# A change to a kernel

A Trainium2 kernel in raw Bass. Each change is traced through the code before it is run; then its result is given, and at the end why.

## The inputs

From the reference program:

~~~python
D_MODEL = 1024
BATCH = 1
SEQ = 256
DEPTH = 1
RET_HEADS = 4
RET_HEAD_DIM = D_MODEL // 2 // RET_HEADS
RET_WIDTH = RET_HEADS * RET_HEAD_DIM
RET_CHUNK = 128
DN_HEADS = 4
DN_HEAD_DIM = D_MODEL // 2 // DN_HEADS
DN_WIDTH = DN_HEADS * DN_HEAD_DIM
DN_CHUNK = 64
CONV_WIDTH = 4
ROPE_THETA = 10000.0
N_GROUPS = 4
EXPERTS_PER_GROUP = 8
N_EXPERTS = N_GROUPS * EXPERTS_PER_GROUP
TOP_K = 2
D_EXPERT = D_MODEL // 2
N_MOD = 6
NORM_EPS = 1e-6
IN_COLS = 4 * RET_WIDTH + 4 * DN_WIDTH + 2 * DN_HEADS
N_MIXERS = 4
EPS = 1e-6
POOL_WINDOWS = (2, 4, 8, 16)
POOL_GROUP = D_MODEL // len(POOL_WINDOWS)
S5_GROUP = 16
S5_GROUPS = D_MODEL // S5_GROUP
S5_STATE = 64
S5_DT_MIN = 1e-3
S5_DT_MAX = 1e-1
LRU_WIDTH = D_MODEL
LRU_BLOCKS = 4
LRU_BLOCK = LRU_WIDTH // LRU_BLOCKS
LRU_CONV = 4
LRU_C = 8.0
SB_HEADS = 16
SB_HEAD_DIM = D_MODEL // SB_HEADS
SB_Q_BLOCK = 128
FFN_HIDDEN = 2816
FFN_CONV = 3
_drawn_inputs = setup_inputs
def setup_inputs(seed=0):
    out = dict(first_inputs(seed))
    for name, value in second_inputs(seed + 1).items():
        if name != "x":
            out[name + "_2"] = value
    return out
def setup_inputs(seed=0):
    import zlib
    import numpy as np
    out = dict(_drawn_inputs(seed))
    spreads = {}
    factors = {'norm1_w': 3.449,
     'dn_norm_w': 4.595,
     'norm2_w': 3.37,
     'b_group': 23.52,
     'b_expert': 4.678,
     'final_norm_w': 102.77,
     'norm_mix_g_2': 74.585,
     'norm_ffn_g_2': 17.694,
     'pool_b_2': 123.33,
     'ffn_conv_b_2': 34.54}
    for name, (base, spread) in spreads.items():
        noise = np.random.default_rng([zlib.crc32(name.encode()), seed]).standard_normal(out[name].shape)
        drawn = base * np.exp(spread * noise) if base else spread * noise
        out[name] = __import__('jax').numpy.asarray(drawn.astype(out[name].dtype))
    for name, factor in factors.items():
        out[name] = (out[name] * factor).astype(out[name].dtype)
    return out
~~~

## The kernel

This version passes the check below. Parts that the changes do not touch are left out, as marked.

~~~python
from contextlib import ExitStack
import numpy as np
import concourse.bass as bass
from concourse import mybir
ALU = mybir.AluOpType
ACT = mybir.ActivationFunctionType
AX = mybir.AxisListType.X
F32 = mybir.dt.float32
F32R = mybir.dt.float32r
I32 = mybir.dt.int32
U32 = mybir.dt.uint32
R = 4
SLOTS = 64
NBLK = 256 // SLOTS
NE = 32
SPARE = 9999.0
MIDDLE = NE // 2
SMALL_LOADS = 12 * 16
WINDOWS = (2, 4, 8, 16)
class Tally:
    def __init__(self, sem):
        self.sem, self.n, self.at = sem, 0, {}
    def up(self, *name):
        self.n += 1
        if name:
            self.at[name] = self.n
        return self.sem, 1
    def now(self):
        return self.sem, self.n
    def of(self, *name):
        return self.sem, self.at[name]
# ... lines 32 to 39 left out
    def take(self, name, keep):
        while self.turn % 8 in self.kept:
            self.turn += 1
        b = self.turn % 8
        self.turn += 1
        self.count[b] += 1
        self.at[name] = (b, self.count[b])
        if keep:
            self.kept.add(b)
        return b, self.count[b]
class Slots:
    def __init__(self):
        self.count, self.at, self.before, self.inside = {}, {}, {}, {}
    def place(self, name, s, transfers=1):
        self.count[s] = self.count.get(s, 0) + transfers
        self.before[name] = self.inside.get(s)
        self.inside[s] = name
        self.at[name] = (s, self.count[s])
class Route:
    def __init__(self, sem, p, jobs, done, bank_free, banks):
        self.p, self.jobs = p, jobs
        self.mm = done
        self.high_rows, self.low_rows, self.spread_ready = (sem(p + n) for n in ("high_rows", "low_rows", "spread_ready"))
        self.picked, self.silu_done = sem(p + "picked"), sem(p + "silu_done")
        self.bank_free, self.banks = bank_free, banks
    def drained(self, *name):
        b, k = self.banks.at[name]
        return self.bank_free[b], k
def weights_after(i):
    if i == NE - 2:
        return (NE - 1,)
    return (i + 2,) if i + 2 < NE - 1 else ()
def constants():
    p = np.arange(128)
    out = {}
    out["ident"] = np.eye(128)
# ... lines 76 to 84 stand in the diff
        same = (p[:, None] // (2 * b)) == (p[None, :] // (2 * b))
        masks.append(same & ((p[:, None] // b) % 2 == 0) & ((p[None, :] // b) % 2 == 1))
    out["masks"] = np.concatenate(masks, axis=1) * 1.0
# ... lines 88 to 90 left out
    for h in range(4):
        lg = np.log1p(-(2.0 ** (-5.0 - h)))
        dec.append(np.where(rel >= 0, np.exp(lg * np.maximum(rel, 0)), 0.0) * 128.0 ** -0.5)
# ... lines 94 to 98 left out
    out["places"] = np.tile((np.arange(128) % SLOTS)[None], (128, 1))
# ... lines 100 to 102 left out
def late_constants():
# ... lines 104 to 106 left out
    for w in WINDOWS:
# ... lines 108 to 110 left out
        own = np.where((u - (s + 128) >= 0) & (u - (s + 128) < w), 1.0 / w, 0.0) - (u == s + 128)
# ... lines 112 to 119 left out
def program(nc, I, out):
    where, n_const = layout()
    ctx = ExitStack()
    with ctx:
        def sb(name, shape, dt=F32):
            return ctx.enter_context(nc.sbuf_tensor(name, shape, dt))
        def sem(name):
            return ctx.enter_context(nc.semaphore(name))
# ... lines 128 to 134 left out
        X = sb("X", [128, 2, 1024])
        with ExitStack() as room_g:
            gates = room_g.enter_context(nc.sbuf_tensor("gates", [128, 2, 1024], F32))
# ... lines 138 to 141 left out
        S = sb("S", [128, 3250])
        posi = sb("posi", [128, 2], I32)
        row_of, gate_of = sb("row_of", [128, 128]), sb("gate_of", [128, 128])
        flag_i = sb("flag_i", [128, 1], I32)
        room_a = ctx.enter_context(ExitStack())
        def sa(name, shape):
            return room_a.enter_context(nc.sbuf_tensor(name, shape, F32))
        arena = sa("arena", [128, 3, 4096])
        proj = sa("proj", [128, 5, 2, 512])
# ... lines 151 to 153 left out
        with ExitStack() as room_h:
            hT = room_h.enter_context(nc.sbuf_tensor("hT", [128, 8, 256], F32))
        hTr = room_a.enter_context(nc.sbuf_tensor("hT_r", [128, 8, 256], F32R))
        CB = sa("consts2", [128, n_const - 258])
# ... lines 158 to 165 left out
        held_r = nc.dram_tensor("held_r", (128, 1280), F32, kind="Internal").ap()
        PS = [ctx.enter_context(nc.psum_tensor(f"ps{i}", [128, 512], F32)) for i in range(8)]
        def cst(name):
            a, n = where[name]
            return C[:, a:a + n] if a < 258 else CB[:, a - 258:a - 258 + n]
# ... lines 171 to 200 left out
        ident, incl, strict, ones = cst("ident"), cst("incl"), cst("strict"), cst("ones")
        eps, sel, half = cst("eps"), cst("sel"), cst("nhalf")
        masks = cst("masks").rearrange("p (l i) -> p l i", l=7)
# ... lines 204 to 215 left out
        VBT = qkv[:, 8:12, :].rearrange("p a b -> p (a b)").rearrange(by_heads, n=2, h=4)
        SQ = MX[:, :, :].rearrange("p n (a t) -> p (n a) t", t=256)
        WT = proj[:, 0:2, :, :].rearrange("p a n c -> p (a n c)")[:, 0:1536].rearrange("p (h c) -> p h c", h=4)
# ... lines 219 to 226 stand in the diff
        ss, rr = small(16), small(16)
        tms = [[small(8) for _ in range(3)] for _ in range(2)]
        cols, ccol = small(56), small(8)
# ... lines 230 to 249 left out
        def segment(seg, n):
            return proj[:, seg, n, :].rearrange(heads4, h=4)
# ... lines 252 to 258 stand in the diff
        pr, es, es2 = ws(2, 4, 8), ws(2, 8), ws(2, 8)
        m1, oh1, sc_1, m2_1 = ws(2, 1), ws(2, 8), ws(2, 8), ws(2, 1)
# ... lines 261 to 264 left out
        SM, slot, cnt = ws(2, 32), ws(2, 2), ws(1)
        pps, place_of = [ws(2, 32), ws(2, 32)], ws(2, 32)
        Q = [KT[:, i, :] for i in range(4)]
# ... lines 268 to 274 stand in the diff
        HD = [flat_p[0:SLOTS, 3072 + 512 * i:3584 + 512 * i] for i in range(2)]
        HTe = [flat_p[:, 4096 + 256 * i:4352 + 256 * i].rearrange("p (c s) -> p c s", c=4) for i in range(2)]
        SL = [RQ[0:SLOTS, 2 * i:2 * i + 2, :].rearrange("p a b -> p (a b)") for i in range(2)]
        YG = RQ[:, 6:8, :].rearrange("p a b -> p (a b)")
        SPREAD = [RQr[:, 4 + i, :] for i in range(2)]
# ... lines 280 to 294 left out
        mm, vd, ad, gd = (Tally(sem(n)) for n in ("matmuls_done", "vector_done", "scalar_done", "gpsimd_done"))
        bank_free = [sem(f"bank_free{b}") for b in range(8)]
        banks = Banks()
        slots = [ring[:, i, :] for i in range(R)] + [arena[:, i, :] for i in range(3)]
        slot_full = [sem(f"slot_full{s}") for s in range(R + 3)]
        half_full = [sem(f"half_full{s}") for s in range(R + 3)]
        units = Slots()
        HIGH = 3
        for name, s in ((("ada", 0), 0), (("ada", 1), 1), (("ada", 2), 2), (("ada", 3), HIGH), (("dn", 1), R + 1), (("dn", 0), R),
                        (("dn", 2), 0), (("proj", 2), 1), (("proj", 0), 2), (("proj", 1), 0), (("ada", 4), 1), (("ada", 5), 2),
                        (("ada", 6), 0), (("ada", 7), 1), (("proj", 3), 2), (("ada", 10), 0), (("ada", 8), 1), (("ada", 9), 0),
                        (("proj", 4), 2), (("ada", 11), 1), (("wo", 0), 0), (("wo", 1), 1)):
            units.place(name, s)
        units.inside[HIGH] = ("high",)
        phase_a = dict(units.count)
        parts = [(kind, i, half) for kind, i in (("proj", 2), ("proj", 0), ("proj", 1), ("proj", 3), ("proj", 4))
                 for half in range(2)] + [("wo", j, half) for half in range(2) for j in range(2)]
        def part_views(s):
            kind, i, half = parts[s]
            slot, cs = units.at[kind, i][0], slice(2048 * half, 2048 * half + 2048)
            high = ring_r[:, HIGH, 2048 * (s % 2):2048 * (s % 2) + 2048]
# ... lines 316 to 329 stand in the diff
        def filled(name):
            s, k = units.at[name]
            return slot_full[s], 16 * k
        def filled_half(name):
            s, k = units.at[name]
            return half_full[s], 16 * (k - phase_a.get(s, 0))
        def drained(*name):
            b, k = banks.at[name]
            return bank_free[b], k
        (const_in, stacks_in, mods_in, consts2_in, x_in, early_in, small_in, finals_in, ffn_gain_in,
         stored) = (sem(n) for n in ("const_in", "stacks_in", "mods_in", "consts2_in", "x_in", "early_in", "small_in",
                                     "finals_in", "ffn_gain_in", "stored"))
        ada_half = sem("ada_half")
        crep_ready, rows_ready, qk_ready, vn_ready, dn_rows, x1_ready = (
            sem(n) for n in ("crep_ready", "rows_ready", "qk_ready", "vn_ready", "dn_rows", "x1_ready"))
        chosen, places_ready, ffn_rows, split_ready, act_ready = (
            sem(n) for n in ("chosen", "places_ready", "ffn_rows", "split_ready", "act_ready"))
        silu_c, qkv_act, qk_squared, softplus_step, qk_exp, exp_decay, head_sq = (
            sem(n) for n in ("silu_c", "qkv_act", "qk_squared", "softplus_step", "qk_exp", "exp_decay", "head_sq"))
        gate_exp, second_sq, mix_rows, w_high, tap_ready, act_high = (
            sem(n) for n in ("gate_exp", "second_sq", "mix_rows", "w_high", "tap_ready", "act_high"))
        pow_ready, gate_rows, decay_ready, masked_ready, rotated, ret_rows, z_weighted, angles = (
            sem(n) for n in ("pow_ready", "gate_rows", "decay_ready", "masked_ready", "rotated", "ret_rows",
                             "z_weighted", "angles"))
        ab_zeroed, chunk_ready_a, chunk_ready_v = sem("ab_zeroed"), sem("chunk_ready_a"), sem("chunk_ready_v")
        rows_made, gated, router_scaled, h2_rows = (sem(n) for n in ("rows_made", "gated", "router_scaled", "h2_rows"))
        overflow_known, shares_ready = sem("overflow_known"), sem("shares_ready")
        split_high, split_low, rows_high, rows_low, mixed_high, gate2_in = (
            sem(n) for n in ("split_high", "split_low", "rows_high", "rows_low", "mixed_high", "gate2_in"))
        first_sq, third_sq, weighted_half, pool_scaled = (sem(n) for n in ("first_sq", "third_sq", "weighted_half", "pool_scaled"))
        main = Route(sem, "", [(e, 0) for e in range(NE)], mm, bank_free, banks)
        more = Route(sem, "more_", [(e, blk) for e in range(NE) for blk in range(1, NBLK)],
                     Tally(sem("more_matmuls_done")), [sem(f"more_bank_free{b}") for b in range(8)], Banks())
        more_full, more_used = [sem(f"more_full{i}") for i in range(3)], {}
        more_vd = Tally(sem("more_vector_done"))
        spilled, restored = sem("spilled"), sem("restored")
        more_places_ready, more_shares_ready = sem("more_places_ready"), sem("more_shares_ready")
        def tensor_program(pe):
            def take(*name, keep=False):
                b, k = banks.take(name, keep)
                if k > 1:
                    pe.wait_ge(bank_free[b], k - 1)
                return PS[b]
            def turn_over(n):
                b = banks.next()
                if banks.count[b]:
                    pe.wait_ge(bank_free[b], banks.count[b])
                for _ in range(n):
                    pe.matmul(PS[b][:, 0:256], ident, C[:, 0:256], start=True, stop=True)
# ... lines 379 to 410 left out
            def gate_total(j, src):
                ps = take("total", j)
                pe.wait_ge(*drained("ada", j))
                pe.matmul(ps[:, :], sel, src, start=True, stop=True).then_inc(*mm.up("total", j))
# ... lines 415 to 430 left out
            pe.transpose(ps[:, 0:56], stacks[0:56, 0, :], ident[0:56, 0:56]).then_inc(*mm.up("cols"))
# ... lines 432 to 527 left out
            def scores(h):
# ... lines 529 to 536 left out
            def retained(n):
                ps = take("ret", n)
                if n == 0:
# ... lines 540 to 544 left out
                    pe.wait_ge(*drained("proj", 2, 1))
# ... lines 546 to 569 left out
            for n in range(2):
                pe.wait_ge(masked_ready, n + 1)
# ... lines 572 to 574 left out
            for level in range(1, 7):
                L2 = LT[level % 2]
                for n in range(2):
                    pe.wait_ge(masked_ready, 2 * level + n + 1)
# ... lines 579 to 647 left out
            def w_out(n, j, g):
# ... lines 649 to 655 left out
                i = four_chunks(wo[n, j], s, n, 2, final=(g == 1))
                if g:
                    i.then_inc(*mm.up("wo", n, j))
# ... lines 659 to 661 left out
            turn_mixed(1, 0)
            wo = {(n, j): take("wo", n, j, keep=True) for n in range(2) for j in range(2)}
            for j in range(2):
# ... lines 665 to 670 stand in the diff
            def turn_x1(n):
                pe.wait_ge(x1_ready, n + 1)
                for g in range(2):
                    four_turned(("x1_turned", n, g), lambda c: eights(X[:, n, :], 4 * g + c))
            def logits(n):
                ps = take("logits", n)
                if n == 0:
                    pe.wait_ge(router_scaled, 1)
                pe.wait_ge(*drained("x1_turned", n, 0))
                pe.wait_ge(*drained("x1_turned", n, 1))
                for k in range(8):
                    i = pe.matmul(ps[:, 0:36], hT[:, k, tok(n)], WRS[:, k, :], start=(k == 0), stop=(k == 7))
                i.then_inc(*mm.up("logits", n))
# ... lines 684 to 691 left out
                              start=(k == 0), stop=(k == 7))
            i.then_inc(*mm.up("rb"))
            logits(0)
# ... lines 695 to 701 stand in the diff
            pe.matmul(ps[:, 32:64], ones, SM[:, 0, :], start=True, stop=False)
            pe.matmul(ps[:, 32:64], strict, SM[:, 1, :], start=False, stop=True).then_inc(*mm.up("rank"))
            ps = take("sizes")
            pe.matmul(ps[:, 0:32], ones, SM[:, 0, :], start=True, stop=False)
            pe.matmul(ps[:, 0:32], ones, SM[:, 1, :], start=False, stop=True).then_inc(*mm.up("sizes"))
            def places():
                ps = take("places", 0)
                for i in range(4):
                    pe.wait_ge(places_ready, i + 1)
                    pe.matmul(ps[:, 0:NE], Q[i], flat[i // 2][:, i % 2, :], start=(i == 0),
                              stop=(i == 3)).then_inc(*mm.up("places", 0, i))
            def shares():
                ps = take("shares", 0)
                for i in range(4):
                    pe.wait_ge(shares_ready, i + 1)
                    pe.matmul(ps[:, 0:NE], Q[i], flat[i // 2][:, i % 2, :], start=(i == 0),
                              stop=(i == 3)).then_inc(*mm.up("shares", 0, i))
            def more_lists(blk):
                for name, ready in (("places", more_places_ready), ("shares", more_shares_ready)):
# ... lines 721 to 723 left out
                    for i in range(4):
                        pe.wait_ge(ready, 4 * (blk - 1) + i + 1)
                        pe.matmul(PS[b][:, 0:NE], Q[i], flat[i // 2][:, i % 2, :], start=(i == 0),
                                  stop=(i == 3)).then_inc(*more.mm.up(name, blk, i))
            def aside():
# ... lines 729 to 739 stand in the diff
                with pe.If(some > 0):
                    for b in range(8):
# ... lines 742 to 746 left out
                    tensor_experts(pe, more, acc, len(more.jobs), None, None, None, None)
                    for b in range(8):
# ... lines 749 to 759 stand in the diff
            full = (more_full[s], 16 * (i + 1))
            return ring[:, s, :].rearrange("p (a b) -> p a b", b=1024 if kind == "w2" else 512), full, full
        def tensor_experts(pe, E, acc, high, aside, before_first, behind_first, middle):
            def take(*name, keep=False):
                b, k = E.banks.take(name, keep)
                if k > 1:
                    pe.wait_ge(E.bank_free[b], k - 1)
                return PS[b]
            def picks(p):
                if E is main and p == 0:
# ... lines 770 to 779 left out
            def up(i):
                u1, half1, full1 = expert_weights(E, "w1", i)
                u3, half3, full3 = expert_weights(E, "w3", i)
                ps = take("up", i)
                for k in range(8):
                    if k % 4 == 0:
                        pe.wait_ge(*E.drained("pick", i // 2, k // 4))
                        pe.wait_ge(*(half1 if k == 0 else full1))
                    pe.matmul(ps[0:SLOTS, :], XTe[i % 2][:, k, :], u1[:, k, :], start=(k == 0), stop=(k == 7))
                    if k % 4 == 0:
                        pe.wait_ge(*(half3 if k == 0 else full3))
                    t = pe.matmul(ps[64:64 + SLOTS, :], XTe[i % 2][:, k, :], u3[:, k, :], start=(k == 0), stop=(k == 7))
                    if k == 3:
                        t.then_inc(*E.mm.up("up_half", i))
                t.then_inc(*E.mm.up("up", i))
            def turn_h(i):
# ... lines 796 to 798 left out
                for c in range(4):
                    t = pe.transpose(ps[:, c * SLOTS:(c + 1) * SLOTS], src[:, c, :], ident[0:SLOTS, 0:SLOTS])
                t.then_inc(*E.mm.up("turn_h", i))
            def down(i):
                u2, half2, full2 = expert_weights(E, "w2", i)
                ps = take("down", i)
                pe.wait_ge(*E.drained("turn_h", i))
# ... lines 806 to 823 stand in the diff
                for n in range(2):
                    for j in range(2):
                        t = pe.matmul(acc[2 * n + j][:, :], SPREAD[i % 2][:, tok(n)], YB[i % 2][:, j, :], start=False, stop=final)
                        if final:
                            t.then_inc(*mm.up("x2", n, j))
# ... lines 829 to 856 left out
        def tensor_last(pe, take, turn_over):
# ... lines 858 to 861 left out
            pe.wait_ge(*filled(("mixer",)))
# ... lines 863 to 919 left out
            for a in range(2):
                for k in range(8):
                    i = pe.matmul(pss[a][:, 0:256], wl[:, k, a, :], HH[:, k, :], start=False, stop=(k == 7))
                i.then_inc(*mm.up("fin", 0, a))
            for h in range(1, 22):
                wh, wl = in_weights(h)
                for a in range(2):
# ... lines 927 to 931 left out
                    i.then_inc(*mm.up("fin", h, a))
            acc = [take("out", a) for a in range(4)]
# ... lines 934 to 949 left out
        def vector_program(ve):
            pow_at = [0]
            def full(*name):
                ve.wait_ge(*mm.of(*name))
                return PS[banks.at[name][0]]
            def free(*name):
                return bank_free[banks.at[name][0]], 1
# ... lines 957 to 974 left out
            def gate_total(j):
                g = gates[:, j // 6, 512 * (j % 2):512 * (j % 2) + 512]
                ve.tensor_tensor(g, full("total", j)[:, :], g, ALU.add).then_inc(*free("total", j))
# ... lines 978 to 1068 left out
            def scores(h):
                ps = full("scores", h)
                if h == 0:
                    ve.wait_ge(*mm.of("rq", 1, 1))
                ve.tensor_tensor(WT[:, h, 0:256], ps[:, 0:256], dec_r[:, h, :], ALU.mult)
                ve.tensor_tensor(WT[:, h, 256:384], ps[:, 256:384], dec_r[:, h, 0:128],
                                 ALU.mult).then_inc(*free("scores", h))
# ... lines 1076 to 1078 left out
            def head_sums(turn, n, junk):
                ve.wait_ge(head_sq, turn)
                ve.tensor_reduce(ss[:, 4 * n + 4:4 * n + 8], junk, AX, ALU.add).then_inc(*vd.up("head_sum", turn))
# ... lines 1082 to 1087 left out
            for n in range(2):
                ve.wait_ge(masked_ready, n + 1)
# ... lines 1090 to 1162 left out
            mixed_low(1, 1)
            ve.wait_ge(*drained("columns", 4))
            ve.scalar_tensor_tensor(modc[:, 3, :], modc[:, 3, :], 1.0, gain[:, 1, :], ALU.add,
# ... lines 1166 to 1171 stand in the diff
                ve.tensor_tensor(part_[:, j, :], ps[:, :], gates[:, 0, 512 * j:512 * j + 512], ALU.mult).then_inc(*free("wo", n, j))
                ve.wait_ge(*drained("wo", n, j))
                ve.tensor_tensor(X[:, n, 512 * j:512 * j + 512], X[:, n, 512 * j:512 * j + 512], part_[:, j, :],
# ... lines 1175 to 1178 left out
            def copy_x1(n):
                ps = full("x1_turned", n, 1)
                ve.tensor_copy(hT[:, 4:8, tok(n)], ps[:, :].rearrange("p (c t) -> p c t", c=4)).then_inc(*free("x1_turned", n, 1))
# ... lines 1182 to 1190 left out
            for n in range(2):
                ve.scalar_tensor_tensor(L[:, n, :], full("logits", n)[:, 0:36], rr[:, n:n + 1], rb, ALU.mult, ALU.add).then_inc(*free("logits", n))
            ve.wait_ge(*drained("logits", 0))
            ve.wait_ge(*drained("logits", 1))
            def first_max(v, k, rev, m, oh, sc, m2_):
                ve.tensor_reduce(m[:, :, 0], v, AX, ALU.max).then_inc(*vd.up())
# ... lines 1197 to 1201 left out
                ve.tensor_reduce(m2_[:, :, 0], sc, AX, ALU.max).then_inc(*vd.up())
# ... lines 1203 to 1208 left out
            ve.tensor_reduce(es, pr.rearrange("p n g e -> p n e g"), AX, ALU.add).then_inc(*vd.up())
# ... lines 1210 to 1222 left out
            for i in range(2):
                vector_pick(ve, main, i)
# ... lines 1225 to 1227 left out
            ve.tensor_reduce(slot[:, 0, :], pps[0], AX, ALU.add).then_inc(*vd.up())
            ve.wait_ge(*drained("rank"))
            ve.tensor_reduce(slot[:, 1, :], pps[1], AX, ALU.add).then_inc(*vd.up())
            def places():
                ve.wait_ge(*vd.now())
                for i in range(4):
# ... lines 1234 to 1239 stand in the diff
            def of_block(to, blk):
                return to[:, :].rearrange("p (e b) -> p e b", b=NBLK)[:, :, blk]
            def share_masks():
                ve.wait_ge(*vd.now())
                for i in range(4):
                    k, n = i // 2, i % 2
                    ve.wait_ge(*mm.of("places", 0, i))
                    ve.tensor_scalar(Q[i], cst("places"), slot[:, k, n:n + 1], gate[:, k, n:n + 1], ALU.is_equal,
                                     ALU.mult).then_inc(shares_ready, 1)
            def shares():
                ve.wait_ge(*mm.of("shares", 0, 3))
                ve.tensor_copy(of_block(gate_of, 0), PS[banks.at["shares", 0][0]][:, 0:NE]).then_inc(*free("shares", 0))
            def more_lists(blk):
                ve.wait_ge(*(more_vd.now() if blk > 1 else vd.now()))
                ve.tensor_scalar(slot, slot, -float(SLOTS), None, ALU.add).then_inc(*more_vd.up())
                ve.wait_ge(*more_vd.now())
                for i in range(4):
                    k, n = i // 2, i % 2
                    ve.wait_ge(*(more.mm.of("shares", blk - 1, i) if blk > 1 else mm.of("shares", 0, i)))
                    ve.tensor_scalar(Q[i], cst("places"), slot[:, k, n:n + 1], cst("ids")[:, i:i + 1], ALU.is_equal,
                                     ALU.mult).then_inc(more_places_ready, 1)
                ve.wait_ge(*more.mm.of("places", blk, 3))
                b = more.banks.at["places", blk][0]
                ve.tensor_scalar(of_block(row_of, blk), PS[b][:, 0:NE], SPARE, None, ALU.add).then_inc(more.bank_free[b], 1)
                for i in range(4):
                    k, n = i // 2, i % 2
                    ve.tensor_scalar(Q[i], cst("places"), slot[:, k, n:n + 1], gate[:, k, n:n + 1], ALU.is_equal,
                                     ALU.mult).then_inc(more_shares_ready, 1)
                ve.wait_ge(*more.mm.of("shares", blk, 3))
# ... lines 1269 to 1275 stand in the diff
                ve.tensor_tensor(e2, m2, m1, ALU.subtract).then_inc(*vd.up("e2"))
                ve.wait_ge(gate_exp, 2)
                ve.tensor_reduce(zs[:, :, 0], eg, AX, ALU.add).then_inc(*vd.up())
# ... lines 1279 to 1284 left out
                ve.wait_ge(*vd.now())
                ve.tensor_tensor(gate[:, 1, :], gate[:, 0, :], e2[:, :, 0], ALU.mult).then_inc(*vd.up())
# ... lines 1287 to 1300 stand in the diff
                ve.wait_ge(finals_in, 48)
                ve.tensor_tensor(v_pb, v_pb, v_psc, ALU.mult).then_inc(*vd.up("bias_scaled"))
            def middle():
                ve.wait_ge(overflow_known, 1)
                some = ve.value_load(flag_i[0:1, 0:1], min_val=0, max_val=1)
                with ve.If(some > 0):
# ... lines 1307 to 1309 left out
                    ve.wait_ge(*more.drained("shares", NBLK - 1))
# ... lines 1311 to 1322 left out
        def vector_experts(ve, E, end, aside, places, gate_values, behind_first, middle):
            def full(*name):
                ve.wait_ge(*E.mm.of(*name))
                return PS[E.banks.at[name][0]]
            def free(*name):
                return E.bank_free[E.banks.at[name][0]], 1
            def up(i):
                ps = full("up", i)
                ve.wait_ge(E.silu_done, i + 1)
                if i > 1:
                    ve.wait_ge(*E.mm.of("turn_h", i - 2))
                ve.tensor_tensor(HD[i % 2], SL[i % 2], ps[64:64 + SLOTS, :], ALU.mult).then_inc(*free("up", i))
            def turn_h(i):
                ps = full("turn_h", i)
                if i > 1:
                    ve.wait_ge(*E.mm.of("down", i - 2))
                ve.tensor_copy(HTe[i % 2], ps[:, 0:4 * SLOTS].rearrange("p (c s) -> p c s", c=4)).then_inc(*free("turn_h", i))
            def gated_rows(i):
# ... lines 1341 to 1343 left out
                ve.tensor_scalar(SPREAD[i % 2], rows, row_of[:, col:col + 1], None, ALU.is_equal).then_inc(E.spread_ready, 1)
# ... lines 1345 to 1347 left out
                ve.scalar_tensor_tensor(YG, ps[:, :], gate_of[:, col:col + 1], g2x, ALU.mult, ALU.mult).then_inc(*free("down", i))
            def low_part(i):
                for j in range(2):
                    own, other = slice(64 * j, 64 * j + 64), slice(64 - 64 * j, 128 - 64 * j)
# ... lines 1352 to 1382 left out
        def pool_weights(ve, g):
            w = slots[units.at["mixer",][0]][:, 2048 + 512 * g:2560 + 512 * g].rearrange("p (c d) -> p c d", c=2)
            if g == 0:
                ve.wait_ge(*filled(("mixer",)))
            ve.tensor_tensor(w, w, v_psc[:, 256 * g:256 * g + 256].unsqueeze(1).to_broadcast([128, 2, 256]),
                             ALU.mult).then_inc(pool_scaled, 1)
        def vector_last(ve, full, free, newton):
            def weighted(n):
                h0 = col_range(0)
                ve.tensor_tensor(V[n][:, h0], full("x2", n, 0)[:, :], v_fin[:, h0], ALU.mult).then_inc(weighted_half, 1)
            def weighted_rest(n):
                h1, ps = col_range(1), full("x2", n, 1)
                ve.wait_ge(first_sq, n + 1)
                ve.tensor_tensor(V[n][:, h1], ps[:, :], v_fin[:, h1], ALU.mult).then_inc(*free("x2", n, 1))
            def mean_squares(n):
                m, t = pair_m[n], tms[n][2][:, 0:1]
                ve.wait_ge(first_sq, n + 1)
                ve.wait_ge(*drained("x2", n, 0))
# ... lines 1401 to 1505 left out
        def scalar_program(ac):
            def full(*name):
                ac.wait_ge(*mm.of(*name))
                return PS[banks.at[name][0]]
            def free(*name):
                return bank_free[banks.at[name][0]], 1
# ... lines 1512 to 1551 left out
            def higher(s):
                kind, i, _ = parts[s]
# ... lines 1554 to 1593 left out
            def project(seg, n):
                ac.activation(proj[:, seg, n, :], full("proj", seg, n)[:, :],
                              ACT.Silu if seg > 2 else ACT.Copy).then_inc(*free("proj", seg, n))
# ... lines 1597 to 1602 left out
            def turn_rotated(seg):
                for n in range(2):
                    ps = full("rq", seg, n)
                    ac.copy(RQ[:, 4 * seg:4 * seg + 4, tok(n)], v4(ps)).then_inc(*free("rq", seg, n))
# ... lines 1607 to 1677 left out
            row_squares("x1_sq", 0, src=X[:, 0, :], junk=MX[:, 0, :], to=ss[:, 0:1])
            for n in range(2):
                ps = full("x1_turned", n, 0)
                ac.copy(hT[:, 0:4, tok(n)], ps[:, :].rearrange("p (c t) -> p c t", c=4)).then_inc(*free("x1_turned", n, 0))
            ac.wait_ge(x1_ready, 2)
            row_squares("x1_sq", 1, src=X[:, 1, :], junk=MX[:, 1, :], to=ss[:, 1:2])
            ac.wait_ge(*vd.of("rr"))
# ... lines 1685 to 1691 stand in the diff
            ac.wait_ge(*drained("columns", 3))
            scalar_rows(ac, main, 0)
            ac.wait_ge(*vd.of("eg"))
            ac.activation(eg, eg, ACT.Exp).then_inc(gate_exp, 1)
# ... lines 1696 to 1702 stand in the diff
                some = ac.value_load(flag_i[0:1, 0:1], min_val=0, max_val=1)
                with ac.If(some > 0):
                    ac.wait_ge(spilled, 64)
# ... lines 1706 to 1708 left out
            scalar_experts(ac, main, NE, aside, middle)
# ... lines 1710 to 1719 left out
        def scalar_experts(ac, E, end, aside, middle):
            def up(i):
                ac.wait_ge(*E.mm.of("up", i))
                ps = PS[E.banks.at["up", i][0]]
                if i > 1:
                    ac.wait_ge(*E.drained("up", i - 2))
                ac.activation(SL[i % 2], ps[0:SLOTS, :], ACT.Silu).then_inc(E.silu_done, 1)
            def high(i):
                if i > 1:
                    ac.wait_ge(*E.mm.of("combine", i - 2))
                ac.wait_ge(*E.drained("down", i))
                for j in range(2):
                    own = slice(64 * j, 64 * j + 64)
                    ac.copy(YB[i % 2][own, j, :], YG[own, :]).then_inc(E.high_rows, 1)
# ... lines 1734 to 1749 left out
        def scalar_last(ac, full, free, row_squares):
            def squares(n):
# ... lines 1752 to 1754 left out
                ac.activation(MX[:, n, col_range(0)], full("x2", n, 0)[:, :], ACT.Square,
                              accum_out=ss[:, 2 * n:2 * n + 1]).then_inc(*free("x2", n, 0))
                ac.wait_ge(*drained("x2", n, 0))
                ac.wait_ge(*drained("x2", n, 1))
# ... lines 1759 to 1771 left out
            ac.wait_ge(*mm.of("x2", 1, 1))
# ... lines 1773 to 1775 left out
            for c in range(1, 8, 2):
                ac.activation(hT[:, c, :], full("mix", c)[:, 0:256], ACT.Copy, scale=fcol[:, 176 + c:177 + c]).then_inc(*free("mix", c))
# ... lines 1778 to 1795 left out
            def silu_gate(h):
                y1 = TH[:, 2 * (h % 4) + 1, :]
                ac.wait_ge(*drained("fin", h, 1))
# ... lines 1799 to 1815 left out
            for a in range(4):
                n, js = a // 2, col_range(a % 2)
                ac.wait_ge(*vd.of("out", a))
                ac.dma_start(o_r[:, n, js], X[:, n, js]).then_inc(stored, 16)
            ac.wait_ge(stored, 64)
        def gpsimd_program(po):
# ... lines 1822 to 1836 left out
            po.wait_ge(*vd.of("gates"))
# ... lines 1838 to 1845 left out
            for n in range(2):
                po.wait_ge(exp_decay, n + 2)
                po.tensor_tensor(DEC[:, n], DEC[:, n], mid(incl, 4), ALU.mult).then_inc(decay_ready, 1)
            def masked(level):
                for n in range(2):
# ... lines 1851 to 1856 left out
                    po.tensor_tensor(LT[level % 2][:, n], AT[:, n], mid(masks[:, level, :], 4), ALU.mult).then_inc(masked_ready, 1)
            def rotate(seg, n):
                pv = proj[:, seg, n, :].rearrange("p (h a f) -> p h a f", h=4, a=2)
                x1, x2 = pv[:, :, 0, :], pv[:, :, 1, :]
# ... lines 1861 to 1865 left out
                po.wait_ge(*drained("proj", seg, n))
# ... lines 1867 to 1870 left out
                po.tensor_tensor(x2, rt[2], rt[3], ALU.add).then_inc(rotated, 1)
            def retained(turn, n):
                head_power(turn, n)
                po.wait_ge(*vd.of("head_scaled", turn))
                po.wait_ge(*drained("proj", 3, n))
                po.tensor_tensor(mixed(n, 0), OR[n], segment(3, n), ALU.mult).then_inc(ret_rows, 1)
            def weight_z(n):
                po.wait_ge(*drained("proj", 4, n))
# ... lines 1879 to 1889 left out
            for n in range(2):
                po.tensor_scalar(ang[:, n, :], cst("freq"), posf[:, n:n + 1], None, ALU.mult).then_inc(*gd.up())
# ... lines 1892 to 1918 left out
            weight_z(1)
            head_power(3, 0)
# ... lines 1921 to 1927 stand in the diff
        def gpsimd_last(po):
            def root(y, m):
# ... lines 1930 to 1936 left out
            for h in range(22):
                y0, y1 = TH[:, 2 * (h % 4), :], TH[:, 2 * (h % 4) + 1, :]
                po.wait_ge(*ad.of("silu", h))
                po.wait_ge(*drained("fin", h, 0))
                po.tensor_tensor(y0, y0, y1, ALU.mult).then_inc(gated, 1)
        def sync_program(sp):
            def used(name):
                if name == ("high",):
                    return mm.of("wo", 1, 1)
                kind, i = name
# ... lines 1947 to 1955 left out
            def used_half(name):
                kind = name[0]
# ... lines 1958 to 1960 left out
            def load(name, src):
                s, _ = units.at[name]
                if units.before[name]:
                    sp.wait_ge(*used(units.before[name]))
# ... lines 1965 to 1989 left out
            sp.dma_start(alog, I["a_log"][0, :].partition_broadcast(128)).then_inc(early_in, 16)
            sp.dma_start(dtb, I["dt_bias"][0, :].partition_broadcast(128)).then_inc(early_in, 16)
            sp.dma_start(CB[:, :], I["consts"][:, 258:n_const]).then_inc(consts2_in, 16)
# ... lines 1993 to 2006 left out
            load_in("proj", 2, 1024)
            load_in("proj", 0, 0)
            load_in("proj", 1, 512)
# ... lines 2010 to 2013 left out
            load_in("proj", 3, 1536)
            load_ada(10)
# ... lines 2016 to 2024 stand in the diff
                return w[e].rearrange("(p c) n -> p c n", c=c)
            def load_halves(*names):
                for half in range(2):
                    for name in names:
                        s, _ = units.at[name]
                        src = expert(*name)
                        a, inner = src.shape[1] // 2, src.shape[2]
                        dst = slots[s].rearrange("p (a b) -> p a b", b=inner)
                        old = units.before[name]
                        if old is None or old[0] == "dn":
                            sp.wait_ge(*mm.of("o1"))
                            sp.wait_ge(*vd.of("head_sum", 4))
                            sp.wait_ge(ret_rows, 2)
                        else:
                            sp.wait_ge(*(used(old) if half else used_half(old)))
                        if half:
                            sp.dma_start(dst[:, a:, :], src[:, a:, :]).then_inc(slot_full[s], 16)
                        else:
                            sp.dma_start(dst[:, 0:a, :], src[:, 0:a, :]).then_inc(half_full[s], 16)
            load_halves(("w1", 0))
# ... lines 2045 to 2054 stand in the diff
            some = sp.value_load(flag_i[0:1, 0:1], min_val=0, max_val=1)
            with sp.If(some > 0):
                sp.wait_ge(*mm.of("down", MIDDLE - 1))
                N = len(more.jobs)
                sp.wait_ge(main.spread_ready, MIDDLE)
                sp.wait_ge(main.low_rows, 2 * MIDDLE)
                sp.wait_ge(*main.drained("up", MIDDLE))
                for g in range(2):
                    sp.wait_ge(*main.drained("pick", MIDDLE // 2, g))
                aside = [(held_r[:, 0:1024], MXr[:, (MIDDLE - 1) % 2, :].bitcast(F32)), (held_r[:, 1024:1280], SPREAD[(MIDDLE - 1) % 2].bitcast(F32)),
# ... lines 2065 to 2069 left out
                def load_more(s, i):
                    kind = ("w1", "w3", "w2")[s]
                    src = expert(kind, more.jobs[i][0])
                    if i:
                        sp.wait_ge(*more.mm.of("down" if kind == "w2" else "up", i - 1))
# ... lines 2075 to 2093 left out
            sp.wait_ge(*used(units.before["mixer",]))
            sp.dma_start(slots[s][:, 0:1536], I["late"]).then_inc(slot_full[s], 16)
            sp.dma_start(slots[s][:, 2048:4096].rearrange("p (a b) -> p a b", b=256),
                         I["pool_w_2"][0].rearrange("g (c p) d -> p (g c) d", p=128)).then_inc(slot_full[s], 16)
# ... lines 2098 to 2106 left out
            for u in range(11):
                s, _ = units.at["fin", u]
                dst = slots[s].rearrange("p (c a n) -> p c a n", c=8, a=2)
                wait_before(("fin", u))
# ... lines 2111 to 2165 left out
~~~

## The check

Each version is built for the chip and then run in the instruction-level simulator with its race detector on. The run must end, and the outputs must be finite and agree with the reference within bounds. A version can fail by a data race, a semaphore race, a deadlock, NaN or inf, wrong values, a read of memory that it has not written, or a refusal by the build. The simulator fills memory that was never written with NaN and refuses most reads of bytes that still belong to an earlier tile.

## Change 1, to the kernel above

~~~diff
--- before.py
+++ after.py
@@ -76,9 +76,9 @@
     out["sel"] = np.repeat((p[:, None] % 32 == 0) * 1.0, 128, axis=1)
     out["nhalf"] = np.full((128, 1), -0.5)
     out["eps"] = np.full((128, 1), 1e-6)
-    out["incl"] = (p[:, None] <= p[None, :]) * 1.0
     out["strict"] = (p[:, None] < p[None, :]) * 1.0
     out["ones"] = np.ones((128, 128))
+    out["incl"] = (p[:, None] <= p[None, :]) * 1.0
     masks = []
     for level in range(7):
         b = 1 << level
@@ -219,8 +219,12 @@
         part = [part_[:, n, :] for n in range(2)]
         by_eights = part_[:, :, :].rearrange("k a b -> k (a b)").rearrange("k (c p) -> k c p", c=8)
         row_high = [v.rearrange("p (k t) -> p k t", k=4) for v in (vrow_r[:, :], gates_r[:, 1, :])]
+        first_at = where["incl"][0] - 258
+        w2_first = [CB[:, first_at:first_at + 1024], CB[:, first_at + 1024:first_at + 2048], gates[:, 1, :],
+                    hT[:, 0:4, :].rearrange("p a b -> p (a b)")]
         late_part = [RQ[:, 4 + 2 * n:6 + 2 * n, :].rearrange("p a b -> p (a b)") for n in range(2)]
-        g2x = hT[:, 0:2, :].rearrange("p a b -> p (a b)")
+        flat_p = proj[:, :, :, :].rearrange("p a b c -> p (a b c)")
+        bias2, g2x = flat_p[:, 1536:2048], flat_p[:, 4608:5120]
         dnw, alog, dtb, rb = small(128), small(4), small(4), small(36)
         b_mod = small(48).rearrange("p (s c) -> p s c", s=6)
         gain = small(16).rearrange("p (a c) -> p a c", a=2)
@@ -252,7 +256,6 @@
         WRS = S[:, angles_at:angles_at + 288].rearrange("p (c n) -> p c n", c=8)
         pick = hT[:, 4:6, :].rearrange("p a b -> p (a b)")[:, 0:4 * SLOTS].rearrange("p (n e s) -> p n e s", e=2, n=2)
         v_ffn, v_fin, v_psc, v_pb = gates[:, 1, :], room, gates[:, 0, :], vrow[:, :]
-        flat_p = proj[:, :, :, :].rearrange("p a b c -> p (a b c)")
         L = ws(2, 36)
         lg = L[:, :, 0:4]
         gm, ohg, sc_g, m2_g = ws(2, 1), ws(2, 4), ws(2, 4), ws(2, 1)
@@ -268,7 +271,7 @@
         gate = small(4).rearrange("p (k n) -> p k n", k=2)
         eg, zs, e2, den = ws(2, 4), ws(2, 1), ws(2, 1), ws(2, 1)
         fcol = small(192)
-        rows = cst("masks")[:, 128:384]
+        rows = hT[:, 5, :]
         XR = flat_p[:, 0:2048].rearrange("p (n d) -> p n d", n=2)
         XT2 = flat_p[:, 2048:3072].rearrange("p (e c s) -> p e c s", e=2, c=8)
         XTe = [flat_p[:, 2048 + 512 * i:2560 + 512 * i].rearrange("p (c s) -> p c s", c=8) for i in range(2)]
@@ -316,14 +319,16 @@
             return ring[:, slot, cs], high, ring_r[:, slot, cs]
         moe_order = [("w1", 0), ("w3", 0), ("w1", 1), ("w3", 1)]
         for i in range(NE):
-            moe_order += [("w2", i)]
+            if i:
+                moe_order += [("w2", i)]
             for k in weights_after(i):
                 moe_order += [("w1", k), ("w3", k)]
         for i, name in enumerate(moe_order):
             units.place(name, (2, 4, 5, 6, 0, 1, 3)[i % 7])
-        units.place(("mixer",), 1, 2)
+        units.place(("mixer",), 0, 2)
         for i, name in enumerate([("fin", u) for u in range(11)] + [("fout", u) for u in range(6)]):
-            units.place(name, (3, 2, 0, 1)[i % R], 2 if name[0] == "fin" else 1)
+            units.place(name, (1, 3, 2, 0)[i % R], 2 if name[0] == "fin" else 1)
+        first_a, first_b = sem("first_down_a"), sem("first_down_b")
         def unit(name, inner):
             s, _ = units.at[name]
             return slots[s].rearrange("p (a b) -> p a b", b=inner)
@@ -665,6 +670,8 @@
                 for n in range(2):
                     w_out(n, j, 0)
             turn_mixed(0, 1)
+            gate_total(10, late_part[0])
+            gate_total(11, late_part[1])
             w_out(0, 0, 1)
             w_out(0, 1, 1)
             turn_mixed(1, 1)
@@ -695,7 +702,11 @@
             turn_over(2)
             turn_x1(1)
             logits(1)
-            turn_over(10)
+            acc = []
+            for n in range(2):
+                for j in range(2):
+                    acc.append(take("x2", n, j, keep=True))
+                    pe.matmul(acc[-1][:, :], ident, X[:, n, 512 * j:512 * j + 512], start=True, stop=False)
             ps = take("rank")
             pe.wait_ge(chosen, 1)
             pe.matmul(ps[:, 0:32], strict, SM[:, 0, :], start=True, stop=True)
@@ -729,11 +740,6 @@
                 ps = take("fcol")
                 pe.transpose(ps[:, 0:96], stacks[0:96, 1, :], ident[0:96, 0:96])
                 pe.transpose(ps[:, 96:192], stacks[0:96, 2, :], ident[0:96, 0:96]).then_inc(*mm.up("fcol"))
-            def behind_first():
-                shares()
-                gate_total(10, late_part[0])
-                gate_total(11, late_part[1])
-            acc = []
             def middle():
                 pe.wait_ge(overflow_known, 1)
                 some = pe.value_load(flag_i[0:1, 0:1], min_val=0, max_val=1)
@@ -749,11 +755,13 @@
                         if more.banks.count[b]:
                             pe.wait_ge(more.bank_free[b], more.banks.count[b])
                     pe.wait_ge(restored, 64)
-            tensor_experts(pe, main, acc, NE, aside, places, behind_first, middle)
+            tensor_experts(pe, main, acc, NE, aside, places, shares, middle)
             turn_over(11)
             banks.kept.clear()
             tensor_last(pe, take, turn_over)
         def expert_weights(E, kind, i):
+            if E is main and kind == "w2" and i == 0:
+                return w2_first, (first_a, 16), (first_b, 32)
             if E is main:
                 return unit((kind, i), 1024 if kind == "w2" else 512), filled_half((kind, i)), filled((kind, i))
             s = ("w1", "w3", "w2").index(kind)
@@ -806,18 +814,14 @@
                 for k in range(4):
                     if k % 2 == 0:
                         pe.wait_ge(*(half2 if k == 0 else full2))
-                    pe.matmul(ps[0:SLOTS, :], HTe[i % 2][:, k, :], u2[:, k, 0:512], start=(k == 0), stop=(k == 3))
-                    t = pe.matmul(ps[64:64 + SLOTS, :], HTe[i % 2][:, k, :], u2[:, k, 512:1024],
+                    w = u2[k] if E is main and i == 0 else u2[:, k, :]
+                    pe.matmul(ps[0:SLOTS, :], HTe[i % 2][:, k, :], w[:, 0:512], start=(k == 0), stop=(k == 3))
+                    t = pe.matmul(ps[64:64 + SLOTS, :], HTe[i % 2][:, k, :], w[:, 512:1024],
                                   start=(k == 0), stop=(k == 3))
                     if k == 1:
                         t.then_inc(*E.mm.up("down_half", i))
                 t.then_inc(*E.mm.up("down", i))
             def combine(i):
-                if not acc:
-                    for n in range(2):
-                        for j in range(2):
-                            acc.append(take("x2", n, j, keep=True))
-                            pe.matmul(acc[-1][:, :], ident, X[:, n, 512 * j:512 * j + 512], start=True, stop=False)
                 pe.wait_ge(E.spread_ready, i + 1)
                 pe.wait_ge(E.low_rows, 2 * i + 2)
                 final = E is main and i == NE - 1
@@ -1166,6 +1170,10 @@
                                     ALU.mult).then_inc(*vd.up("scale2"))
             ve.wait_ge(*vd.now())
             ve.tensor_tensor(WRS, WR[:, :, :], modc[:, 3, :].unsqueeze(2).to_broadcast([128, 8, 36]), ALU.mult).then_inc(router_scaled, 1)
+            ve.wait_ge(gate2_in, 32)
+            for i in range(2):
+                own = slice(64 * i, 64 * i + 64)
+                ve.tensor_tensor(g2x[own, :], full("total", 10 + i)[own, :], bias2[own, :], ALU.add).then_inc(*free("total", 10 + i))
             def residual(n, j):
                 ps = full("wo", n, j)
                 ve.wait_ge(*vd.now())
@@ -1234,6 +1242,7 @@
                     k, n = i // 2, i % 2
                     ve.tensor_scalar(Q[i], cst("places"), slot[:, k, n:n + 1], cst("ids")[:, i:i + 1], ALU.is_equal,
                                      ALU.mult).then_inc(places_ready, 1)
+                ve.tensor_reduce(cnt, full("sizes")[:, 0:32], AX, ALU.max).then_inc(*free("sizes"))
                 ve.wait_ge(*mm.of("places", 0, 3))
                 ps = PS[banks.at["places", 0][0]]
                 ve.tensor_scalar(of_block(row_of, 0), ps[:, 0:NE], SPARE, None, ALU.add).then_inc(*free("places", 0))
@@ -1269,7 +1278,6 @@
                 b = more.banks.at["shares", blk][0]
                 ve.tensor_copy(of_block(gate_of, blk), PS[b][:, 0:NE]).then_inc(more.bank_free[b], 1)
             def gate_values():
-                ve.tensor_reduce(cnt, full("sizes")[:, 0:32], AX, ALU.max).then_inc(*free("sizes"))
                 ve.wait_ge(*drained("sizes"))
                 ve.tensor_scalar(flag_i[:, :], cnt, SLOTS + 0.5, None, ALU.is_gt).then_inc(overflow_known, 1)
                 ve.tensor_tensor(eg, lg, bc(gm, 2, 4), ALU.subtract).then_inc(*vd.up("eg"))
@@ -1287,14 +1295,8 @@
                 share_masks()
             def behind_first():
                 shares()
-                ve.wait_ge(gate2_in, 16)
-                gate_total(10)
-                gate_total(11)
                 ve.wait_ge(*drained("total", 10))
                 ve.wait_ge(*drained("total", 11))
-                for i in range(2):
-                    ve.tensor_copy(g2x[64 * i:64 * i + 64, :], gates[64 * i:64 * i + 64, 1, 512 * i:512 * i + 512]).then_inc(*vd.up("g2x"))
-                ve.wait_ge(*vd.of("g2x"))
                 ve.wait_ge(rows_made, 4)
             def aside():
                 ve.tensor_copy(fcol, full("fcol")[:, 0:192]).then_inc(*free("fcol"))
@@ -1685,7 +1687,6 @@
             for n in range(2):
                 ac.activation(XR[:, n, :].rearrange("t (c p) -> t c p", c=8), X[:, n, :].rearrange("t (p c) -> t c p", c=8),
                               ACT.Copy, scale=rr[:, n:n + 1]).then_inc(h2_rows, 1)
-            ac.dma_start(gates[:, 1, :], I["b_ada"][0, 5120:6144].partition_broadcast(128)).then_inc(gate2_in, 16)
             ac.dma_start(v_fin, I["final_norm_w"].partition_broadcast(128)).then_inc(finals_in, 16)
             ac.dma_start(v_psc, I["pool_scale_2"][0, :].partition_broadcast(128)).then_inc(finals_in, 16)
             ac.dma_start(v_pb, I["pool_b_2"][0, :].partition_broadcast(128)).then_inc(finals_in, 16)
@@ -1696,7 +1697,7 @@
             ac.wait_ge(*vd.of("e2"))
             ac.activation(e2, e2, ACT.Exp).then_inc(gate_exp, 1)
             def aside():
-                ac.wait_ge(*vd.of("g2x"))
+                ac.wait_ge(*mm.of("down", 0))
                 ac.dma_start(v_ffn, I["norm_ffn_g_2"][0, :].partition_broadcast(128)).then_inc(ffn_gain_in, 16)
             def middle():
                 ac.wait_ge(overflow_known, 1)
@@ -1921,7 +1922,7 @@
             head_power(4, 1)
             row_power("x1_sq", 0, n=0)
             row_power("x1_sq", 1, n=1)
-            po.wait_ge(*mm.of("x1_turned", 1, 1))
+            po.wait_ge(*mm.of("logits", 1))
             for j in range(4):
                 po.tensor_scalar(rows[:, 64 * j:64 * j + 64], cst("places")[:, 0:64], 64.0 * j, None, ALU.add).then_inc(rows_made, 1)
             gpsimd_last(po)
@@ -2016,9 +2017,17 @@
             load_ada(8)
             load_ada(9)
             load_in("proj", 4, 3584)
+            sp.wait_ge(*mm.of("rq", 1, 1))
+            for i in range(2):
+                sp.dma_start(bias2[64 * i:64 * i + 64, :],
+                             I["b_ada"][0, 5120 + 512 * i:5632 + 512 * i].partition_broadcast(64)).then_inc(gate2_in, 16)
             load_ada(11)
             load(("wo", 0), w_out[:, :, 0:512])
             load(("wo", 1), w_out[:, :, 512:1024])
+            w2_src = I["w2"][0][0].rearrange("(p c) n -> p c n", c=4)
+            sp.wait_ge(masked_ready, 14)
+            sp.wait_ge(*drained("scores", 3))
+            sp.dma_start(CB[:, first_at:first_at + 2048].rearrange("p (a b) -> p a b", b=1024), w2_src[:, 0:2, :]).then_inc(first_a, 16)
             chunks = {"w1": (I["w1"][0], 8), "w3": (I["w3"][0], 8), "w2": (I["w2"][0], 4)}
             def expert(kind, e):
                 w, c = chunks[kind]
@@ -2045,10 +2054,19 @@
             load_halves(("w3", 0))
             load_halves(("w1", 1), ("w3", 1))
             def load_rest(i):
-                load_halves(("w2", i))
+                if i:
+                    load_halves(("w2", i))
                 for k in weights_after(i):
                     load_halves(("w1", k), ("w3", k))
-            for i in range(MIDDLE - 1):
+            load_rest(0)
+            load_halves(("w2", 1))
+            sp.wait_ge(*mm.of("wo", 1, 1))
+            sp.dma_start(w2_first[2], w2_src[:, 2, :]).then_inc(first_b, 16)
+            sp.wait_ge(*mm.of("logits", 1))
+            sp.dma_start(w2_first[3], w2_src[:, 3, :]).then_inc(first_b, 16)
+            for k in weights_after(1):
+                load_halves(("w1", k), ("w3", k))
+            for i in range(2, MIDDLE - 1):
                 load_rest(i)
             load_halves(("w2", MIDDLE - 1))
             sp.wait_ge(overflow_known, 1)
~~~

### Trace

1. Hunks in order.
- `incl` moves behind `ones` in the constants.
- `w2_first` is four 1024-wide views: two in `CB` from `first_at`, `gates[:, 1, :]`, and `hT[:, 0:4]`. `g2x` moves to `flat_p[:, 4608:5120]`, and `bias2` is `flat_p[:, 1536:2048]`. `flat_p` is defined earlier.
- `rows` moves to `hT[:, 5, :]`.
- `("w2", 0)` leaves `moe_order`. The mixer takes slot 0, the tail slots become (1, 3, 2, 0), and two semaphores are added.
- PE: totals 10 and 11 move beside `w_out`. The four `x2` banks are taken after `logits(1)`. `down(0)` reads `w2_first`.
- Vector: `g2x` is formed before the residuals, and the `sizes` reduction moves into `places()`.
- Scalar: the `gates[:, 1]` bias load goes, and `v_ffn` waits on `down 0`.
- GpSimd: `rows` waits on `logits 1`.
- Sync: bias and `w2_first` loads are added, and the loop is split.

2. Does `CB[:, first_at:first_at + 2048]` cover only dead constants? `ident` 128, `sel` 128, `nhalf` 1 and `eps` 1 make 258, so `CB` begins with `strict` and `ones`, and `first_at` is 256. From there come `incl` 128, `masks` 7 * 128 = 896 (1024 so far), and four decay blocks of 256 = 1024. The sum is 2048. `strict` and `ones`, which `rank` and `sizes` read later, lie before it. `places`, `freq` and `ids` come after it, as far as the printed lines show.

3. Are the old readers of that range finished? The last mask wait is `2 * level + n + 1` with level 6 and n 1, which is 14. Sync waits `masked_ready, 14` and `drained("scores", 3)`. The second follows the vector reads of `dec_r`. `incl` is read in the `decay_ready` products, earlier on GpSimd. Further readers of `incl` stand in left-out lines. The old `rows`, which lived in `masks`, has moved away, so this overwrite closes.

4. `w2_first[2]` is loaded after `mm.of("wo", 1, 1)`. The high rows in `gates_r[:, 1]` serve that product, and the residuals read only `gates[:, 0]`. The old bias DMA into `gates[:, 1]` is removed, and `v_ffn` waits for `down 0`, after PE's reads. `w2_first[3]` is loaded after `logits 1`, the last printed reader of `hT[:, 0:4]`. `pick` takes 256 columns, which is `hT[:, 4]`, and `rows` is `hT[:, 5]`, written after `logits 1`. The three are disjoint.

5. Do the new weight waits cover the data? The halves wait for `first_a` 16 before k = 0 and `first_b` 32 before k = 2. `first_b` receives exactly two DMAs of 16, so 32 means both have landed. The Trainium skill warns about intermediate values of a shared DMA semaphore; no wait uses 16 here. `gate2_in` likewise has two DMAs and one wait of 32. Chunk k of `w2_src` matches `u2[:, k, :]`.

6. `bias2` is segment 1, n = 1. Its DMA waits for `rq 1 1`, PE's read of that segment. `WT` ends at column 1536. `XR` later covers 1024 to 2048, but scalar waits `vd.of("rr")`, which the vector engine issues after forming `g2x`; the skill gives that queue as strict FIFO. `g2x` is segment 4, n = 1; `HTe` ends at 4608. The z product that used the segment precedes `mixed_low(1, 1)`, which stands before the new write.

7. Is the new `g2x` arithmetic right? Rows 0 to 63 take total 10 plus bias 5120 to 5631, and rows 64 to 127 take total 11 plus bias 5632 to 6143. That is the layout of the removed copies. Each instruction has one PSUM input, and all starts match at 0 or 64. `late_part` is read before `SPREAD` and `YG` reuse it, since those wait on later events.

8. Can the early totals hang PE? Four banks are kept by `wo`. The other four can hold turned (0,1), total 10, total 11 and turned (1,1), with 512 columns each. Vector drains the totals before the residuals, and `turn_x1` comes only after `x1_ready`. `ada 11` must be consumed before `wo 1` can enter its slot 1, so its bank entry exists. Its drain stands in left-out lines.

9. Slots: `w2 i` now has index 3i + 3 for i from 1 to 29. The first four names keep 2, 4, 5, 6. Index 4 is `w1 2` in slot 0, 5 is `w3 2` in 1, 6 is `w2 1` in 3, and 7 is `w1 3` in 2. Sync issues in that order. Middle: `w1 16` is 46, slot 0; `w3 16` is 47, slot 1; `w2 15` is 48, slot 3. The overflow path uses ring 0 to 2, and sync first waits for `down 15` and the drain of `up 16`, so these are consumed. End: `w1 30` is 88, slot 0; `w3 30` 89, slot 1; `w2 29` 90, slot 3; `w2 30` 91, slot 2. The mixer follows `w1 30`, and fin 0 to 3 take 1, 3, 2, 0, so they follow `w3 30`, `w2 29`, `w2 30` and the mixer. The new tuple fits the one-unit shift.

10. Does holding four `x2` banks early starve PE? Four banks rotate for `rank`, `sizes`, picks, places, ups and shares. `sizes` is now drained in `places()` before the wait for the places matmuls. The added instruction needs only `mm.of("sizes")`, issued earlier by PE. The identity matmuls read `X` after `x1_ready` 2 and open their banks with `start=True`; later combines use `start=False`. Each group has its own bank.

11. Could new waits form a cycle? Sync waits for `wo 1 1` and then `logits 1` with `w1 0` to `w3 2` and `w2 1` already issued, and PE needs no later weight to reach `logits 1`. Scalar's `aside` waits for `down 0`, which needs scalar's `up(0)` first. Where `aside` is called is left out, and nothing printed puts it before `up(0)`.

12. No printed line yields a fault. The riskiest access is the first `w2` DMA over `incl`, `masks` and the decays, closed by `masked_ready` 14 and `drained("scores", 3)`. The remaining risk lies in left-out aliases, the place of `aside`, and bank order in the first expert. The forecast is that the version passes.

Verdict before the run: it passes the check (chance of passing: 75 in 100).

### Result

The version failed with a data race.

~~~text
RaceCondition: Single-core race (core 0)
READ(gate_of) without proper synchronization with prior op WRITE(gate_of) which is DVE instruction #272, but this READ is only synchronized with DVE instructions through #271.
Prior Instruction I-10780 : DVE TensorCopy wait:S[matmuls_done]>=163 out=[dt.float32@gate_of_set:[[128, 128], [4, 32]]] in=[dt.float32@ps0_set:[[512, 128], [1, 32]]]  update:S[bank_free0]++1
Current Instruction I-10786 : DVE TensorScalarPtr wait:S[matmuls_done]>=165 out=[dt.float32@RQ_set+1536:[[2048, 128], [1, 512]]] in=[dt.float32@ps1_set:[[512, 128], [1, 512]], dt.float32@gate_of_set:[[128, 128], [1, 1]], dt.float32@proj_set+4608:[[5120, 128], [1, 512]]] op0=AluOpType.mult reverse0=False op1=AluOpType.mult reverse1=False apply_transpose=False is_tensor_scalar_addr=False is_scalar_tensor_tensor=True is_tensor_tensor_scan=False negate_second_output=False  update:S[bank_free1]++1
~~~

## Trying a fix

The message names a read of `gate_of` by vector instruction I-10786, unsynchronized with its write by I-10780, vector instruction #272; the read is ordered only through #271. I-10780 is the `tensor_copy` in `shares()`, which waits for matmul count 163 and increments `bank_free0`. I-10786 is the `scalar_tensor_tensor` into `YG` in `gated_rows`: it waits for count 165, and its `proj_set+4608` operand is `g2x`. Count 165 does not include that copy. Before the change, the `g2x` copies followed `shares()`, and `ve.wait_ge(*vd.of("g2x"))` ordered the copy too. The change removed that wait; the older drains of totals 10 and 11 cannot replace it. A wait for the drain of `("shares", 0)` must follow `shares()`. One wait in `behind_first` suffices; the overflow path already has `more.drained("shares", NBLK - 1)`.

~~~diff
--- before.py
+++ after.py
@@ -1296,4 +1296,5 @@
             def behind_first():
                 shares()
+                ve.wait_ge(*drained("shares", 0))
                 ve.wait_ge(*drained("total", 10))
                 ve.wait_ge(*drained("total", 11))
~~~

The added wait counts the increment of the `gate_of` copy itself, so the first `YG` product can no longer pass it. The copy stands earlier in the same queue and needs only the shares matmuls, so no cycle arises and no count changes. `row_of` is written earlier and is covered by the later waits through #271. The remaining risk is a second fault behind this one, in the `hT` or `CB` reuse or a left-out alias. Chance of passing: 82 in 100.

The patched version passed the check.

The run confirms that one wait closes the race and that no second fault lay behind it in this check; the patched version was not run on a chip. The patch cures the fault: it waits on the increment of the `gate_of` copy itself. It keeps the whole change. The call that puts `behind_first()` before the first `gated_rows` product stands in left-out lines, so the try rested on them; the passing run bears it out.

## Why change 1 failed

The deciding rule is the message's: on the vector engine, a read needs a wait or an explicit drain that covers the same engine's earlier write, and a later place in the vector queue is neither. What protected these lines before were waits on instructions issued after the copy: the drains of totals 10 and 11, whose `gate_total` calls then followed `shares()`, and the wait for `g2x`. The change moved the producers of those drains ahead of the copy and deleted the wait for `g2x`.

On a chip, the Trainium skill's VectorE page measures a stale `[P,1]` scalar read with no semaphore between two consecutive ops, but says that one intervening DVE op removes it. The `SPREAD` `tensor_scalar` in `gated_rows` stands before the read, so harm is unlikely; the failing version was not run on one.

The trace in hindsight. No step visited `behind_first()` on the vector engine. Step 1's Vector line names only the new `g2x` and the `sizes` move, and leaves out the deletion of `ve.wait_ge(*vd.of("g2x"))`. Step 6 checked the new `g2x` writes but not what the removed wait had covered besides `g2x`. Step 10 mentions shares only as a bank user. Step 12's "No printed line yields a fault" is false and rested on an incomplete list; the access it calls the riskiest is not the one that failed.

The printed code pointed to it: reading the operands of the `YG` line one by one, and asking for each which wait now stands between its write and this read, would have found `gate_of` without one in the printed lines. Lines 1341 to 1343 and 1345 to 1347 of `gated_rows` are left out; that they hold no such wait is known from the message. The `rows_made` increments follow GpSimd's wait for `logits 1`, and nothing printed orders them after the copy, so the wait for them could not help.

The slot numbers in step 9 recount correctly.

To carry over. When a change deletes a wait on a late instruction or moves its producers earlier, list every earlier access that the wait also covered, on that engine or through it, and find for each what now orders it before the access that conflicts with it, pointer scalars included.
